# A change to a kernel

A Trainium2 kernel in raw Bass. Each change is traced through the code before it is run; then its result is given, and at the end why.

## The inputs

From the reference program:

~~~python
D_MODEL = 1024
BATCH = 1
SEQ = 256
DEPTH = 2
NORM_EPS = 1e-6
ROPE_THETA = 500000.0
A_HEADS = 4
A_HEAD_DIM = 64
A_WIDTH = A_HEADS * A_HEAD_DIM
A_DECAY_LORA = 64
A_ICLR_LORA = 64
A_GATE_LORA = 160
A_GN_EPS = 64e-5
A_SIZES = (A_WIDTH, A_WIDTH, A_WIDTH, A_DECAY_LORA, A_ICLR_LORA, A_GATE_LORA)
A_PROJ = sum(A_SIZES)
B_HEADS = 4
B_HEAD_DIM = 64
B_WIDTH = B_HEADS * B_HEAD_DIM
B_ROT_DIM = B_HEAD_DIM // 4
B_PATTERNS = ((128, 1), (512, 4), (2048, 16))
B_BLOCK = 128
B_PROJ = 3 * B_WIDTH
C_HEADS = 4
C_NOPE_DIM = 128
C_ROPE_DIM = 64
C_V_DIM = 128
C_Q_LORA = 256
C_KV_LORA = 128
C_WIDTH = C_HEADS * C_V_DIM
C_Q_BLOCK = 128
C_PROJ = C_Q_LORA + C_KV_LORA + C_ROPE_DIM
MIX_WIDTH = A_WIDTH + B_WIDTH + C_WIDTH
P_TOTAL = A_PROJ + B_PROJ + C_PROJ
D_FF = ((8 * D_MODEL + 767) // 768) * 256
GRID_W = 64
CTX_LEN = 256
N_MIXERS = 2
N_HEADS = 8
N_KV_HEADS = 2
HEAD_DIM = D_MODEL // N_HEADS
KV_REP = N_HEADS // N_KV_HEADS
Q_BLOCK = 128
WINDOW = 128
RMS_EPS = 1e-6
def setup_inputs(seed=0):
    out = dict(first_inputs(seed))
    for name, value in second_inputs(seed + 1).items():
        if name != "x":
            out[name + "_2"] = value
    return out
def setup_inputs(seed=0):
    import zlib
    import numpy as np
    out = dict(_drawn_inputs(seed))
    spreads = {}
    factors = {'a_decay_up': 4.263,
     'a_k_k': 5.293,
     'a_k_a': 4.251,
     'a_ln_w': 4.844,
     'a_ln_b': 4.436,
     'c_q_norm_g': 7.952,
     'c_kv_norm_g': 6.126,
     'norm1_gain_2': 8.0,
     'norm2_gain_2': 4.331,
     'q_norm_gain_2': 8.0,
     'k_norm_gain_2': 8.0,
     'attn_sinks_2': 8.0}
    for name, (base, spread) in spreads.items():
        noise = np.random.default_rng([zlib.crc32(name.encode()), seed]).standard_normal(out[name].shape)
        drawn = base * np.exp(spread * noise) if base else spread * noise
        out[name] = __import__('jax').numpy.asarray(drawn.astype(out[name].dtype))
    for name, factor in factors.items():
        out[name] = (out[name] * factor).astype(out[name].dtype)
    return out
~~~

## The kernel

This version passes the check below. Parts that the changes do not touch are left out, as marked.

~~~python
import math
from contextlib import ExitStack, contextmanager
import numpy as np
import concourse.bass as bass
from concourse import mybir
F32 = mybir.dt.float32
U32 = mybir.dt.uint32
I32 = mybir.dt.int32
ALU = mybir.AluOpType
ACT = mybir.ActivationFunctionType
AX = mybir.AxisListType.X
ds = bass.ds
P = 128
DEPTH = 2
SEQ = 256
# ... lines 16 to 38 left out
PEER_HEADS, TOPK, N_KEYS = 8, 16, 128
SLOTS = PEER_HEADS * TOPK
RING = 8
HALF = RING // 2
CTX_RING = 4
# ... lines 44 to 91 left out
    put("iota16", np.tile(np.arange(16), (P, 1)))
# ... lines 93 to 103 left out
class Names(dict):
    def __getattr__(self, name):
        return self[name]
# ... lines 107 to 110 left out
    def link(ins, sem=own):
# ... lines 112 to 116 left out
def stage(nc, names, buffers=()):
    with ExitStack() as ctx:
        own = nc.next_id()
        s = Names({n: ctx.enter_context(nc.semaphore(f"{n}_{own}")) for n in names.split()})
        b = Names({n: ctx.enter_context(nc.sbuf_tensor(f"{n}_{own}", shape, dt)) for n, shape, dt in buffers})
        with nc.Block() as block:
            yield block, s, b
        for n in names.split():
            nc.sync.sem_clear(s[n])
        nc.all_engine_barrier()
class WeightRing:
    def __init__(self, mem, groups):
        self.mem, self.groups = mem, groups
        self.count = []
        at = [0] * WSLOTS
        for g, parts in enumerate(groups):
            at[g % WSLOTS] += 16 * len(parts(None))
            self.count.append(at[g % WSLOTS])
        self.started = 0
# ... lines 136 to 165 left out
def first_groups(d):
# ... lines 167 to 169 left out
    def latent(l):
        def part(a, b):
# ... lines 172 to 202 left out
        def _(sp):
            sp.dma_start(m.c[:, :], d.consts).then_inc(s.loaded, 16)
            sp.wait_ge(s.loaded, 16)
        @block.vector
        def _(v):
            v.memset(m.vrow[:, :], 0.0).then_inc(s.cleared, 1)
# ... lines 209 to 211 left out
        def _(sp):
            sp.dma_start(b.rows[:, :, :], source.rearrange("(t p) f -> p t f", p=P)).then_inc(s.loaded, 16)
        @block.tensor
        def _(pe):
            pe.wait_ge(s.loaded, 16)
            for j in range(KT // 2):
                for k in range(2):
                    for t in range(TT):
                        f = (2 * j + k) * P
                        ins = pe.transpose(m.ps[:, j, (k * TT + t) * P:(k * TT + t + 1) * P],
                                           b.rows[:, t, f:f + P], m.ident)
                ins.then_inc(s.turned, 1)
        @block.scalar
        def _(act):
            for j in range(KT // 2):
                act.wait_ge(s.turned, j + 1)
                act.activation(out[:, 2 * j:2 * j + 2, :].rearrange("p k t -> p (k t)"), m.ps[:, j, :],
                               ACT.Copy).then_inc(s.copied, 1)
# ... lines 230 to 234 left out
        def _(sp):
            sp.dma_start(b.pos_i[:, :], d.positions[0].partition_broadcast(P)).then_inc(s.loaded, 16)
        @block.scalar
        def _(act):
            act.wait_ge(s.reduced, 1)
            act.activation(m.rope[:, :, :, :].rearrange("p a b t -> p (a b t)"),
                           b.angle[:, :, :, :].rearrange("p a b t -> p (a b t)"), ACT.Sin).then_inc(s.sin_done, 1)
# ... lines 242 to 266 left out
        def _(sp):
            for r, n, w, src in parts:
                sp.dma_start(m.vrow[r:r + n, 0:w], src).then_inc(s.rows_in, 16)
        @block.tensor
        def _(pe):
            pe.wait_ge(s.rows_in, 16 * len(parts))
            pe.transpose(m.ps[:, 0, 0:P], m.vrow[:, :], m.ident).then_inc(s.turned, 1)
        @block.scalar
        def _(act):
            act.wait_ge(s.turned, 1)
            act.activation(out[:, :], m.ps[:, 0, 0:P], ACT.Copy).then_inc(s.vec_done, 1)
NORM_SEMS = "squared summed root normed step_n rooted"
def norm_buffers(n):
    return [("sq", [P, KT, n], F32), ("rstd", [P, n], F32)]
# ... lines 281 to 283 left out
        ins = pe.matmul(m.ps[:, bank, 0:n], m.ones, b.sq[:, k, :], start=(k == 0), stop=(k == KT - 1))
# ... lines 285 to 299 left out
        for (src, c0, c1), (gain, shift) in zip(sources, gains):
# ... lines 301 to 319 left out
        def _(sp):
            ring.load(sp, G_IN, G_UQ + WSLOTS, l)
        @block.gpsimd
        def _(pool):
            rows.fetch(pool, "in_projection")
# ... lines 325 to 393 left out
        def _(pool):
            rows.fetch(pool, "rwkv")
# ... lines 396 to 629 left out
def attention(m, s, b, units, between=None):
# ... lines 631 to 633 left out
    def tensor(pe):
        def scores(i):
# ... lines 636 to 644 left out
        def turn(i):
# ... lines 646 to 697 left out
    def vector(v):
        link = chain(v, s.step_v)
        def top(i):
# ... lines 701 to 727 left out
def unit(pieces, keys, scale, values, dest, rows=slice(0, P), hide=None, count=None, sink=None):
    return Names(pieces=pieces, n_keys=keys, scale=scale, vals=values, dest=dest, rows=rows, hide=hide, seen=count,
                 sink=sink)
def latent_heads(nc, m, d, ring, l, b2, rows):
    sems = ("step_v sq_done sum_done root_done normed prod_done copied rope_in rope_done roped used")
    with stage(nc, sems, [("csq", [P, 3, SEQ], F32), ("crs", [P, 2, SEQ], F32), ("t1", [P, 2, SEQ], F32),
# ... lines 734 to 740 left out
        def _(sp):
            ring.load(sp, G_UQ + WSLOTS, G_OUT + WSLOTS, l)
        @block.gpsimd
        def _(pool):
            rows.fetch(pool, "latent_heads")
        @block.tensor
        def _(pe):
# ... lines 748 to 773 left out
            for h in range(4):
                ins = pe.matmul(m.ps[:, 3 + h // 2, (h % 2) * SEQ:(h % 2 + 1) * SEQ], ukv[:, h * 256:h * 256 + P],
                                m.ckv[:, :], start=True, stop=True)
                if h % 2:
                    ins.then_inc(s.prod_done, 1)
            for t in range(TT):
                pe.matmul(m.ps[:, 5 + t, :], m.ckv[:, t * P:(t + 1) * P],
                          ukv.rearrange("p (h e) -> p h e", h=4)[:, :, P:256], start=True, stop=True).then_inc(s.prod_done, 1)
            pe.wait_ge(s.prod_done, 7)
            pe.sem_inc(m.w_used, 1)
            pe.wait_ge(s.copied, 3)
# ... lines 785 to 787 left out
        def _(act):
# ... lines 789 to 794 left out
            for j in range(2):
                act.wait_ge(s.prod_done, j + 1)
                act.activation(flat(b2.cqn[:, 2 * j:2 * j + 2, :]), m.ps[:, 5 + j, :], ACT.Copy).then_inc(s.copied, 1)
            act.wait_ge(s.prod_done, 3)
            act.activation(flat(b2.cqr[:, :, :]), m.ps[:, 7, :], ACT.Copy).then_inc(s.copied, 1)
            for j in range(2):
                act.wait_ge(s.prod_done, 4 + j)
                act.activation(flat(b2.ckn[:, 2 * j:2 * j + 2, :]), m.ps[:, 3 + j, :], ACT.Copy).then_inc(s.copied, 1)
            for t in range(TT):
                act.wait_ge(s.prod_done, 6 + t)
                act.activation(b2.cv[:, t, :], m.ps[:, 5 + t, :], ACT.Copy).then_inc(s.copied, 1)
        @block.vector
        def _(v):
# ... lines 808 to 833 left out
            v.sem_inc(s.roped, 1)
# ... lines 835 to 855 left out
        def _(pool):
            rows.fetch(pool, "attention")
        @block.tensor
        def _(pe):
            tensor(pe)
        @block.scalar
        def _(act):
            scalar(act)
        @block.vector
        def _(v):
            vector(v)
            rows.take_rest(v, "attention")
def out_projection(nc, m, ring, l, group, src, targets, n, prefetch, rows=None):
    with stage(nc, "prod_done added") as (block, s, b):
        @block.sync
        def _(sp):
            ring.load_to(sp, prefetch) if l is None else ring.load(sp, prefetch[0], prefetch[1], l)
        if rows:
            @block.gpsimd
            def _(pool):
                rows.fetch(pool, "out_projection")
        @block.tensor
        def _(pe):
            for j in range(KT):
# ... lines 880 to 886 left out
                ins.then_inc(s.prod_done, 1)
                if j % 4 == 3:
                    pe.wait_ge(s.prod_done, j + 1)
                    pe.sem_inc(m.w_used, 1)
        @block.vector
        def _(v):
            for j in range(KT):
                v.wait_ge(s.prod_done, j + 1)
                for dst, c0, gate in targets:
                    ps = m.ps[:, j, c0:c0 + SEQ]
                    if gate is None:
                        v.tensor_tensor(dst[:, j, :], dst[:, j, :], ps, ALU.add).then_inc(s.added, 1)
                    else:
                        v.scalar_tensor_tensor(out=dst[:, j, :], in0=ps, scalar=gate(j), in1=dst[:, j, :],
                                               op0=ALU.mult, op1=ALU.add).then_inc(s.added, 1)
# ... lines 902 to 905 left out
def feed_forward(nc, m, ring, l, rows):
    with stage(nc, NORM_SEMS + " gu_done sig_done gated acted down_done added step_v",
# ... lines 908 to 912 left out
        def _(sp):
            ring.load(sp, G_OUT + 2 + WSLOTS, G_DOWN + ND, l)
        @block.gpsimd
        def _(pool):
            rows.fetch(pool, "feed_forward")
        @block.tensor
        def _(pe):
            norm_pe(pe, m, s, b, SEQ)
            pe.wait_ge(s.normed, KT)
            for j in range(FF_TILES):
# ... lines 923 to 933 left out
                if j % 2:
                    pe.wait_ge(s.gu_done, j + 1)
                    pe.sem_inc(m.w_used, 1)
            for gi in range(ND):
# ... lines 938 to 949 left out
                pe.sem_inc(m.w_used, 1)
        @block.scalar
        def _(act):
            norm_act(act, m, s, b, sources, SEQ)
            for j in range(FF_TILES):
                act.wait_ge(s.gu_done, j + 1)
                if j >= 4:
                    act.wait_ge(s.gated, j - 3)
                act.activation(b.sg[:, j % 4, :], m.ps[:, GU[j % 4], 0:SEQ], ACT.Sigmoid).then_inc(s.sig_done, 1)
        @block.vector
        def _(v):
# ... lines 961 to 969 left out
            for i in range(4):
                v.tensor_tensor(m.xT[:, 2 * i:2 * i + 2, :].rearrange("p k t -> p (k t)"),
                                m.xT[:, 2 * i:2 * i + 2, :].rearrange("p k t -> p (k t)"), m.ps[:, 2 + i, :],
                                ALU.add).then_inc(s.added, 1)
class ContextRows:
    SHARE = dict(in_projection=36, rwkv=52, latent_heads=8, attention=32, out_projection=16, feed_forward=112)
    def __init__(self, nc, m, d, l):
        self.nc, self.m, self.d, self.l = nc, m, d, l
        self.taken = 0
        at, self.until = 0, {}
        for name, n in self.SHARE.items():
            at += n
            self.until[name] = (at - n, at)
        assert self.until["attention"][1] == SLOTS and at == 2 * SLOTS
# ... lines 984 to 987 left out
            def _(sp):
                sp.dma_start(m.h_now[:, :], m.kept_h[ds(l, 1)].rearrange("o p f -> (o p) f")).then_inc(s.h_in, 16)
                sp.wait_ge(s.h_in, 16)
            @block.vector
            def _(v):
                v.tensor_copy(m.expert_now[:, :], m.ctx_expert[:, ds(l, 1), :].rearrange("p o k -> p (o k)")).then_inc(
                    s.ready, 1)
                v.tensor_copy(m.weight_now[:, :], m.ctx_weight[:, ds(l, 1), :].rearrange("p o k -> p (o k)")).then_inc(
                    s.ready, 1)
                v.memset(m.ctx_sum[:, :], 0.0).then_inc(s.ready, 1)
# ... lines 998 to 1009 left out
    def take(self, v, n):
        m = self.m
        for r in range(self.taken, min(self.taken + n, self.end_of_stage)):
            row, k = m.ctx_ring[:, r % CTX_RING, :], r % SLOTS
            v.wait_ge(m.ctx_row_in[r % CTX_RING], self.l * (2 * SLOTS // CTX_RING * 16) + 16 * (r // CTX_RING + 1))
# ... lines 1015 to 1017 left out
            else:
                v.wait_ge(m.ctx_used, r)
                v.scalar_tensor_tensor(out=m.ctx_sum[:, :], in0=row, scalar=m.weight_now[:, k:k + 1],
                                       in1=m.ctx_sum[:, :], op0=ALU.mult, op1=ALU.add).then_inc(m.ctx_used, 1)
# ... lines 1022 to 1028 left out
            def _(v):
                gelu_weights(v, chain(v, s.step_v), s, b.th[:, :], m.ctx_dots[:, :], m.weight_now[:, :], m.weight_now[:, :], 1)
            @block.scalar
            def _(act):
                gelu_tanh(act, s, b.th[:, :], 1)
# ... lines 1034 to 1037 left out
            def _(sp):
                sp.dma_start(m.kept_sum[ds(l, 1)].rearrange("o p f -> (o p) f"), m.ctx_sum[:, :]).then_inc(s.kept, 16)
                sp.wait_ge(s.kept, 16)
# ... lines 1041 to 1044 left out
def gelu_weights(v, link, s, th, dots, weight, out, turn):
# ... lines 1046 to 1049 left out
    v.wait_ge(s.tanh_out, turn)
    link(v.scalar_tensor_tensor(out=out, in0=th, scalar=1.0, in1=out, op0=ALU.add, op1=ALU.mult))
def gelu_tanh(act, s, th, turn):
    act.wait_ge(s.tanh_in, turn)
    act.activation(th, th, ACT.Tanh, scale=math.sqrt(2 / math.pi)).then_inc(s.tanh_out, 1)
# ... lines 1055 to 1064 left out
    rows = ContextRows(nc, m, d, l)
# ... lines 1066 to 1095 left out
    ring = WeightRing(m, first_groups(d))
# ... lines 1097 to 1102 left out
        def _(pe):
            norm_pe(pe, m, s, b, SEQ)
        @block.scalar
        def _(act):
            norm_act(act, m, s, b, [(m.xT, 0, SEQ)], SEQ)
        @block.vector
        def _(v):
            norm_dve(v, chain(v, s.step_v), m, s, b, m.xT, [(m.xT, 0, SEQ)],
                     [(lambda k: m.vcol(VEC1["final_norm_g"] + k), None)])
def write_out(nc, m, d):
    with stage(nc, "turned copied written", [("rows", [P, TT, D], F32)]) as (block, s, b):
        @block.tensor
        def _(pe):
            for t in range(TT):
                for j in range(2):
                    for k in range(4):
                        ins = pe.transpose(m.ps[:, 2 * t + j, k * P:(k + 1) * P],
                                           m.xT[:, 4 * j + k, t * P:(t + 1) * P], m.ident)
                    ins.then_inc(s.turned, 1)
        @block.scalar
        def _(act):
            for i in range(2 * TT):
                act.wait_ge(s.turned, i + 1)
                act.activation(b.rows[:, i // 2, (i % 2) * 512:(i % 2 + 1) * 512], m.ps[:, i, :], ACT.Copy).then_inc(
                    s.copied, 1)
        @block.sync
        def _(sp):
            for t in range(TT):
                sp.wait_ge(s.copied, 2 * t + 2)
                sp.dma_start(d.out[0, t * P:(t + 1) * P, :], b.rows[:, t, :]).then_inc(s.written, 16)
            sp.wait_ge(s.written, 16 * TT)
# ... lines 1134 to 1139 left out
        m.const = lambda n: m.c[:, CONST_AT[n][0]:CONST_AT[n][0] + CONST_AT[n][1]]
# ... lines 1141 to 1146 left out
        m.xT = sb("xT", [KT, SEQ])
# ... lines 1148 to 1171 left out
        def _(sp):
            sp.dma_start(m.sink[:, 0, :], d.attn_sinks_2[0].partition_broadcast(P)).then_inc(s.loaded, 16)
        @block.vector
        def _(v):
            v.wait_ge(s.loaded, 16)
            v.tensor_scalar(m.sink[:, 1, :], m.sink[:, 0, :], -1.0, None, ALU.mult).then_inc(s.negated, 1)
# ... lines 1178 to 1183 left out
def modulation(nc, m, ring, g0):
    with stage(nc, "sig_done silu_done prod_done copied turned step_v",
# ... lines 1186 to 1188 left out
        def _(sp):
            ring.load_to(sp, g0 + NG_ADA + WSLOTS)
        @block.scalar
        def _(act):
            act.activation(b.sig[:, :], cond, ACT.Sigmoid).then_inc(s.sig_done, 1)
            for g in range(NG_ADA):
                act.wait_ge(s.prod_done, g + 1)
                if g >= 2:
                    act.wait_ge(s.turned, g - 1)
                act.activation(b.row[:, g % 2, :], m.ps[0:2, g % 2, :], ACT.Copy).then_inc(s.copied, 1)
        @block.tensor
        def _(pe):
            pe.wait_ge(s.silu_done, 1)
            for g in range(NG_ADA + 1):
                if g < NG_ADA:
                    ring.landed(pe, g0 + g)
                    if g >= 2:
                        pe.wait_ge(s.copied, g - 1)
# ... lines 1207 to 1209 left out
                    ins.then_inc(s.prod_done, 1)
                    pe.wait_ge(s.prod_done, g + 1)
                    pe.sem_inc(m.w_used, 1)
                if g:
                    pe.wait_ge(s.copied, g)
# ... lines 1215 to 1217 left out
                    ins.then_inc(s.turned, 1)
        @block.vector
        def _(v):
# ... lines 1221 to 1224 left out
            v.wait_ge(s.turned, NG_ADA)
# ... lines 1226 to 1232 left out
LATENTS, CONTEXT = 0, 1
# ... lines 1234 to 1237 left out
def project_qkv(nc, m, ring, g0, parts, q_cols):
# ... lines 1239 to 1241 left out
    with stage(nc, NORM_SEMS + " prod_done sq_done sum_done root2 head_normed rope_done roped v_done v_copied step_v",
# ... lines 1243 to 1248 left out
        def _(sp):
            ring.load_to(sp, g0 + NG_QKV + WSLOTS)
        @block.tensor
        def _(pe):
            norm_pe(pe, m, s, b, N)
            pe.wait_ge(s.normed, len(parts) * KT)
            def project(j):
# ... lines 1256 to 1263 left out
                ins.then_inc(s.prod_done, 1)
                if j % 4 == 3:
                    pe.wait_ge(s.prod_done, j + 1)
                    pe.sem_inc(m.w_used, 1)
# ... lines 1268 to 1293 left out
            pe.sem_inc(m.w_used, 1)
        @block.scalar
        def _(act):
# ... lines 1297 to 1303 left out
            for j in range(T + 1):
                if j < T:
                    act.wait_ge(s.prod_done, j + 1)
# ... lines 1307 to 1336 left out
def second_attention(nc, m, kind):
    with stage(nc, ATT_SEMS, attention_buffers(SEQ + CTX)) as (block, s, b):
        n = CTX if kind == "context" else SEQ + CTX
        units = []
        for h in range(N_HEADS):
            g = h // (N_HEADS // N_KV)
            for t in range(TT):
                q = slice(t * P, (t + 1) * P)
# ... lines 1345 to 1351 left out
        def _(pe):
            tensor(pe)
        @block.scalar
        def _(act):
            scalar(act)
# ... lines 1357 to 1365 stand in the diff
        def _(sp):
            sp.dma_start(b.subk[:, :, :], d.peer_sub_keys_2[i].rearrange("s k e -> k s e")).then_inc(s.keys_in, 16)
            ring.load_to(sp, g0 + NG_PQ + WSLOTS)
        @block.tensor
        def _(pe):
            pe.wait_ge(s.keys_in, 16)
            for half in range(2):
                ins = pe.transpose(m.ps[:, 6, half * P:(half + 1) * P], b.subk[:, half, :], m.ident)
            ins.then_inc(s.keys_turned, 1)
            norm_pe(pe, m, s, b, SEQ)
            pe.wait_ge(s.normed, KT)
            def project(j):
                if j % 4 == 0:
                    ring.landed(pe, g0 + j // 4)
                if j >= 4:
                    pe.wait_ge(s.copied, j - 3)
# ... lines 1382 to 1385 left out
                ins.then_inc(s.prod_done, 1)
                if j % 4 == 3:
                    pe.wait_ge(s.prod_done, j + 1)
                    pe.sem_inc(m.w_used, 1)
            def score(j):
                pe.wait_ge(s.copied, j + 1)
                if j == 0:
                    pe.wait_ge(s.keys_copied, 1)
                    pe.wait_ge(s.root, 1)
                if j % 2 == 0 and j >= 4:
                    pe.wait_ge(s.scores_copied, j // 2 - 1)
# ... lines 1397 to 1400 left out
                ins.then_inc(s.scores_done, 1)
# ... lines 1402 to 1406 left out
            for t in range(2 * TT):
                if t >= 2:
                    pe.wait_ge(s.h_copied, t - 1)
# ... lines 1410 to 1412 left out
                ins.then_inc(s.turned, 1)
        @block.scalar
        def _(act):
            act.wait_ge(s.keys_turned, 1)
            act.activation(b.subT[:, :, :].rearrange("p z k -> p (z k)"), m.ps[:, 6, 0:256], ACT.Copy).then_inc(s.keys_copied, 1)
            norm_act(act, m, s, b, sources, SEQ)
            for j in range(T + 2):
                if j < T:
                    act.wait_ge(s.prod_done, j + 1)
                    if j >= 4:
                        act.wait_ge(s.scores_done, j - 3)
                    act.activation(b.pq[:, j % 4, :], m.ps[:, j % 4, 0:SEQ], ACT.Copy).then_inc(s.copied, 1)
                if j >= 3 and j % 2:
                    h = (j - 3) // 2
                    act.wait_ge(s.scores_done, 2 * h + 2)
                    act.activation(m.scores[:, :, 2 * h:2 * h + 2, :].rearrange("p t z k -> p z t k"),
                                   m.ps[:, 6 + h % 2, :].rearrange("p (z t k) -> p z t k", z=2, t=TT),
                                   ACT.Copy).then_inc(s.scores_copied, 1)
            for t in range(2 * TT):
# ... lines 1432 to 1533 stand in the diff
    assert NB == 2
    with stage(nc, "row_used staged half_open step_v tanh_in tanh_out acc_done turned added routed " + ROUTE_SEMS,
               [("ring", [P, RING, D], F32), ("stage_idx", [P, RING], U32), ("dots", [P, SLOTS], F32),
                ("w", [P, SLOTS], F32), ("th", [P, SLOTS], F32), ("acc", [P, 2, D], F32)] + ROUTE_BUFFERS) as (block, s, b):
# ... lines 1538 to 1540 left out
        def _(pool):
            def fetch(blk, part, h, at, staged):
                pool.tensor_copy(b.stage_idx[:, h * HALF:(h + 1) * HALF], m.expert[:, blk, at]).then_inc(s.staged, 1)
                pool.wait_ge(s.staged, staged)
                pool.sem_inc(s.half_open, 1)
# ... lines 1546 to 1549 left out
            for blk in range(NB):
                for part in range(2):
                    base = (2 * blk + part) * ITER
                    first = 0
                    if blk and part == 0:
                        pool.wait_ge(s.routed, 1)
                    if base == 0:
                        for h in range(2):
                            fetch(0, 0, h, slice(h * HALF, (h + 1) * HALF), h + 1)
                        first = 1
                    with pool.Fori(first, ITER) as it:
                        for h in range(2):
                            pool.wait_ge(s.row_used, it * RING + (base * RING + h * HALF - HALF))
                            fetch(blk, part, h, ds(it * RING + h * HALF, HALF), it * 2 + (base * 2 + h + 1))
# ... lines 1564 to 1570 stand in the diff
                if part == 0:
                    v.scalar_tensor_tensor(out=b.ring[:, j, :], in0=b.ring[:, j, :], scalar=1.0, in1=m.htok[:, blk, :],
                                           op0=ALU.mult, op1=ALU.mult, accum_out=b.dots[:, at]).then_inc(s.row_used, 1)
                else:
                    v.wait_ge(s.row_used, it * RING + (base * RING + j - 1))
                    acc = b.acc[:, j % 2, :]
                    v.scalar_tensor_tensor(out=acc, in0=b.ring[:, j, :], scalar=b.w[:, at], in1=acc, op0=ALU.mult,
                                           op1=ALU.add).then_inc(s.row_used, 1)
            for blk in range(NB):
                for part in range(2):
                    base = (2 * blk + part) * ITER
                    if part:
                        v.wait_ge(s.row_used, base * RING)
                        if blk:
                            v.wait_ge(s.added, blk)
# ... lines 1586 to 1593 left out
                    else:
                        with v.Fori(0, ITER) as it:
                            for j in range(RING):
                                take(blk, part, base, it, j)
                if blk == 0:
                    v.sem_inc(s.routed, 1)
                v.wait_ge(s.row_used, (2 * blk + 2) * SLOTS)
                link(v.tensor_tensor(b.acc[:, 0, :], b.acc[:, 0, :], b.acc[:, 1, :], ALU.add), s.acc_done)
                res, c0, z = blocks[blk]
                v.wait_ge(s.turned, blk + 1)
                for k in range(KT):
                    ins = v.scalar_tensor_tensor(out=res[:, k, c0:c0 + P], in0=m.ps[:, k // 4, (k % 4) * P:(k % 4 + 1) * P],
                                                 scalar=m.mod[:, G2 + k, z:z + 1], in1=res[:, k, c0:c0 + P],
                                                 op0=ALU.mult, op1=ALU.add)
                    if k < KT - 1:
                        link(ins)
# ... lines 1610 to 1618 stand in the diff
                pe.wait_ge(s.acc_done, blk + 1)
                if blk:
                    pe.wait_ge(s.added, blk)
                for k in range(KT):
                    ins = pe.transpose(m.ps[:, k // 4, (k % 4) * P:(k % 4 + 1) * P], b.acc[:, 0, k * P:(k + 1) * P], m.ident)
                ins.then_inc(s.turned, 1)
    m.rows_before += 2 * NB * ITER * 16
PRELUDE = [(0, "ada_w_2"), (0, "w_qkv_2"), (0, "w_o_2"), (0, "peer_w_q_2")]
LATENT_PARTS = PRELUDE[1:] + [(1, "ada_w_2"), (1, "w_qkv_2"), (1, "w_o_2"), (1, "peer_w_q_2")]
def context_first(nc, m, d):
    with ExitStack() as ctx:
        sb = lambda n, shape, dt=F32: ctx.enter_context(nc.sbuf_tensor(n, [P] + shape, dt))
        m.cT, m.hT = sb("cT_first", [KT, CTX]), sb("hT_first", [KT, CTX])
        m.qT, m.kT, m.vtok = sb("qT_first", [N_HEADS, CTX]), sb("kT_first", [N_KV, CTX]), sb("vtok_first", [TT, 256])
        m.scores, m.htok = sb("scores_first", [TT, 2 * PEER_HEADS, N_KEYS]), sb("htok_first", [TT, D])
        m.expert, m.weight = m.ctx_expert, m.ctx_weight
        ring = WeightRing(m, second_groups(d, PRELUDE))
        second_vectors(nc, m, d, 0)
        turn_rows(nc, m, d.ctx_2[0], m.cT)
        modulation(nc, m, ring, 0)
        g = NG_ADA
        project_qkv(nc, m, ring, g, [(m.cT, CONTEXT)], CTX)
        second_attention(nc, m, "context")
# ... lines 1642 to 1649 stand in the diff
                sp.dma_start(m.kept_k, m.kT[:, :, :]).then_inc(s.kept, 16)
                sp.dma_start(m.kept_v, m.vtok[:, :, :]).then_inc(s.kept, 16)
                sp.dma_start(m.kept_c, m.cT[:, :, :]).then_inc(s.kept, 16)
                sp.dma_start(m.kept_h.rearrange("t p f -> p t f"), m.htok[:, :, :]).then_inc(s.kept, 16)
                sp.wait_ge(s.kept, 64)
        ring.clear(nc)
def gate(m, part, z):
    return lambda j: m.mod[:, part + j, z:z + 1]
def context_back(nc, m):
    with stage(nc, "loaded sums_in turned added step_v", [("sums", [P, TT, D], F32)]) as (block, s, b):
        @block.sync
        def _(sp):
            sp.dma_start(b.sums[:, :, :], m.kept_sum.rearrange("t p f -> p t f")).then_inc(s.sums_in, 16)
            sp.dma_start(m.cT[:, :, :], m.kept_c).then_inc(s.loaded, 16)
            sp.dma_start(m.kT[:, :, SEQ:SEQ + CTX], m.kept_k).then_inc(s.loaded, 16)
            sp.dma_start(m.vtok[:, TT:2 * TT, :], m.kept_v).then_inc(s.loaded, 16)
            sp.wait_ge(s.loaded, 48)
        @block.tensor
        def _(pe):
            pe.wait_ge(s.sums_in, 16)
            for j in range(KT // 2):
                for k in range(2):
                    for t in range(TT):
                        f = (2 * j + k) * P
                        ins = pe.transpose(m.ps[:, j, (k * TT + t) * P:(k * TT + t + 1) * P], b.sums[:, t, f:f + P], m.ident)
                ins.then_inc(s.turned, 1)
        @block.vector
        def _(v):
            v.wait_ge(s.loaded, 48)
            for k in range(KT):
                v.wait_ge(s.turned, k // 2 + 1)
                v.scalar_tensor_tensor(out=m.cT[:, k, :], in0=m.ps[:, k // 2, (k % 2) * SEQ:(k % 2 + 1) * SEQ],
                                       scalar=gate(m, G2, CONTEXT)(k), in1=m.cT[:, k, :], op0=ALU.mult,
                                       op1=ALU.add).then_inc(s.added, 1)
def second_block(nc, m, d):
    with ExitStack() as ctx:
        sb = lambda n, shape, dt=F32: ctx.enter_context(nc.sbuf_tensor(n, [P] + shape, dt))
        N = SEQ + CTX
        m.cT, m.hT = sb("cT", [KT, SEQ]), sb("hT", [KT, N])
        m.sink, m.latent = sb("sink", [2, N_HEADS]), sb("latent", [4, SEQ])
        m.htok = sb("htok", [TT, D])
        m.expert, m.weight = sb("expert", [TT, SLOTS], U32), sb("weight", [TT, SLOTS])
        m.row_in = [ctx.enter_context(nc.semaphore(f"row_in{j}")) for j in range(RING)]
        m.rows_before = 0
        ring = WeightRing(m, second_groups(d, LATENT_PARTS))
        with stage(nc, "loaded") as (block, s, b):
            @block.sync
            def _(sp):
                ring.load_to(sp, WSLOTS)
                sp.dma_start(m.latent[:, :, :], d.latent).then_inc(s.loaded, 16)
                sp.wait_ge(s.loaded, 16)
        load_sinks(nc, m, d)
        g = 0
        for i in range(DEPTH):
# ... lines 1704 to 1708 left out
            with ExitStack() as att:
                sba = lambda nm, shape: att.enter_context(nc.sbuf_tensor(f"{nm}_{i}", [P] + shape, F32))
                m.qT, m.kT, m.vtok = sba("qT", [N_HEADS, SEQ]), sba("kT", [N_KV, N]), sba("vtok", [N // P, 256])
                if i == 0:
                    context_back(nc, m)
                project_qkv(nc, m, ring, g, [(m.xT, LATENTS)] + ([(m.cT, CONTEXT)] if i else []), SEQ)
                g += NG_QKV
                second_attention(nc, m, "window" if i else "global")
# ... lines 1717 to 1725 stand in the diff
          "ada_w_2 ada_b_2 norm1_gain_2 norm2_gain_2 w_qkv_2 q_norm_gain_2 k_norm_gain_2 w_o_2 attn_sinks_2 peer_w_q_2 "
          "peer_sub_keys_2 peer_u_2 peer_v_2").split()
def kernel(**inputs):
    import numpy as _np
# ... lines 1730 to 1733 left out
    arrays, d = {}, Names()
    for name in INPUTS + ["consts", "latent"]:
        a = CONSTS if name == "consts" else LATENT if name == "latent" else _np.ascontiguousarray(inputs[name])
        arrays[f"in_{name}"] = a
        d[name] = nc.dram_tensor(f"in_{name}", a.shape, _mybir.dt.from_np(a.dtype), kind="ExternalInput").ap()
# ... lines 1739 to 1742 left out
~~~

## The check

Each version is built for the chip and then run in the instruction-level simulator with its race detector on. The run must end, and the outputs must be finite and agree with the reference within bounds. A version can fail by a data race, a semaphore race, a deadlock, NaN or inf, wrong values, a read of memory that it has not written, or a refusal by the build. The simulator fills memory that was never written with NaN and refuses most reads of bytes that still belong to an earlier tile.

## Change 1, to the kernel above

~~~diff
--- before.py
+++ after.py
@@ -1357,9 +1357,116 @@
         @block.vector
         def _(v):
             vector(v)
-def peer_queries(nc, m, d, ring, g0, i, source, z):
-    with stage(nc, NORM_SEMS + " keys_in keys_turned keys_copied prod_done copied scores_done scores_copied turned h_copied step_v",
-               norm_buffers(SEQ) + [("subk", [P, 2, P], F32), ("subT", [P, 2, P], F32), ("pq", [P, 4, SEQ], F32)]) as (block, s, b):
+ROUTE_SEMS = "step_r shifted exped"
+ROUTE_BUFFERS = [("left", [P, 2, 256], F32), ("val", [P, 2 * PEER_HEADS, TOPK], F32), ("idx", [P, 2 * PEER_HEADS, TOPK], U32),
+                 ("idxf", [P, 2 * PEER_HEADS, TOPK], F32), ("cand", [P, PEER_HEADS, 256], F32),
+                 ("top", [P, PEER_HEADS, TOPK], F32), ("pos", [P, PEER_HEADS, TOPK], U32), ("ab", [P, 2, SLOTS], U32),
+                 ("abf", [P, 2, SLOTS], F32), ("pick", [P, 2, SLOTS], F32), ("tot", [P, PEER_HEADS], F32)]
+class Route:
+    STEPS = 26
+    def __init__(self, v, m, s, b, i, blk, clock, turn=0):
+        self.v, self.m, self.s, self.b, self.i, self.blk, self.turn = v, m, s, b, i, blk, turn
+        self.clock = clock
+    def pace(self, ins, lag=0):
+        self.clock[0] += 1
+        ins.then_inc(self.s.step_r, 1)
+        if self.clock[0] > lag:
+            self.v.wait_ge(self.s.step_r, self.clock[0] - lag)
+    def best16(self, rows):
+        v, left = self.v, [self.b.left[:, n, 0:row.shape[-1]] for n, (_, _, row) in enumerate(rows)]
+        for val, idx, row in rows:
+            self.pace(v.max(out=val[:, 0:8], in_=row), 1)
+        for val, idx, row in rows:
+            self.pace(v.max_index(out=idx[:, 0:8], in_max=val[:, 0:8], in_values=row), 1)
+        for (val, idx, row), rest in zip(rows, left):
+            self.pace(v.match_replace(out=rest, in_to_replace=val[:, 0:8], in_values=row, imm_value=-3.0e38), 1)
+        for (val, idx, row), rest in zip(rows, left):
+            self.pace(v.max(out=val[:, 8:16], in_=rest), 1)
+        for (val, idx, row), rest in zip(rows, left):
+            self.pace(v.max_index(out=idx[:, 8:16], in_max=val[:, 8:16], in_values=rest), 1)
+    @staticmethod
+    def heads_needed(n):
+        if n < 8:
+            return 2 * (n // 4) + 1 + min(n % 4, 1)
+        if n < 12:
+            return 4
+        return 2 * (n // 4 - 1) + 1 + min(n % 4, 1) if n < 20 else PEER_HEADS
+    def step(self, n):
+        if n < 8:
+            self.two_heads(n // 4, n % 4)
+        elif n < 12:
+            self.experts(0, n - 8)
+        elif n < 20:
+            self.two_heads(n // 4 - 1, n % 4)
+        elif n == 20:
+            self.shift()
+        elif n < 25:
+            self.experts(1, n - 21)
+        else:
+            self.weights()
+    def two_heads(self, q, n):
+        v, m, b = self.v, self.m, self.b
+        H = slice(2 * q, 2 * q + 2)
+        grid = [P, 2, TOPK, TOPK]
+        if n < 2:
+            j = 4 * q + 2 * n
+            self.best16([(b.val[:, r, :], b.idx[:, r, :], m.scores[:, self.blk, r, :]) for r in (j, j + 1)])
+        elif n == 2:
+            v.wait_ge(self.s.step_r, self.clock[0])
+            val = b.val[:, 4 * q:4 * q + 4, :].rearrange("p (h z) k -> p h z k", z=2)
+            self.pace(v.tensor_tensor(b.cand[:, H, :].rearrange("p h (a c) -> p h a c", a=TOPK),
+                                      val[:, :, 0, :].unsqueeze(3).broadcast_to(grid),
+                                      val[:, :, 1, :].unsqueeze(2).broadcast_to(grid), ALU.add))
+        else:
+            self.best16([(b.top[:, h, :], b.pos[:, h, :], b.cand[:, h, :]) for h in (2 * q, 2 * q + 1)])
+    def shift(self):
+        v, b = self.v, self.b
+        v.wait_ge(self.s.step_r, self.clock[0])
+        self.pace(v.tensor_copy(b.tot[:, :], b.top[:, :, 0]))
+        self.pace(v.tensor_tensor(b.top[:, :, :], b.top[:, :, :],
+                                  b.tot[:, :].unsqueeze(2).broadcast_to([P, PEER_HEADS, TOPK]), ALU.subtract))
+        v.sem_inc(self.s.shifted, 1)
+    def experts(self, g, n):
+        v, m, b = self.v, self.m, self.b
+        G = PEER_HEADS // 2
+        H, S = slice(G * g, G * (g + 1)), slice(G * TOPK * g, G * TOPK * (g + 1))
+        grid = [P, G, TOPK, TOPK]
+        if n == 0:
+            v.wait_ge(self.s.step_r, self.clock[0])
+            pos = b.pos[:, H, :].rearrange("p h k -> p (h k)")
+            self.pace(v.tensor_scalar(b.ab[:, 0, S], pos, 4, None, ALU.logical_shift_right))
+            self.pace(v.tensor_scalar(b.ab[:, 1, S], pos, 15, None, ALU.bitwise_and))
+            self.pace(v.tensor_copy(b.abf[:, :, S], b.ab[:, :, S]))
+            self.pace(v.tensor_copy(b.idxf[:, 2 * G * g:2 * G * (g + 1), :], b.idx[:, 2 * G * g:2 * G * (g + 1), :]))
+        elif n < 3:
+            half = n - 1
+            one_hot = b.cand[:, H, :].rearrange("p h (k a) -> p (h k) a", a=TOPK)
+            eq = b.cand[:, H, :].rearrange("p h (k a) -> p h k a", a=TOPK)
+            idx = b.idxf[:, 2 * G * g:2 * G * (g + 1), :].rearrange("p (h z) k -> p h z k", z=2)
+            self.pace(v.tensor_tensor(one_hot, b.abf[:, half, S].unsqueeze(2).broadcast_to([P, G * TOPK, TOPK]),
+                                      m.const("iota16").unsqueeze(1).broadcast_to([P, G * TOPK, TOPK]), ALU.is_equal))
+            self.pace(v.tensor_tensor(eq, eq, idx[:, :, half, :].unsqueeze(2).broadcast_to(grid), ALU.mult))
+            self.pace(v.tensor_reduce(b.pick[:, half, S], one_hot, AX, ALU.add))
+        else:
+            self.pace(v.scalar_tensor_tensor(out=b.pick[:, 0, S], in0=b.pick[:, 0, S], scalar=float(N_KEYS),
+                                             in1=b.pick[:, 1, S], op0=ALU.mult, op1=ALU.add))
+            self.pace(v.tensor_scalar(m.expert[:, self.blk, S], b.pick[:, 0, S], float(self.i * N_KEYS * N_KEYS), None,
+                                      ALU.add))
+    def weights(self):
+        v, m, b = self.v, self.m, self.b
+        v.wait_ge(self.s.exped, self.turn + 1)
+        self.pace(v.tensor_reduce(b.tot[:, :], b.top[:, :, :], AX, ALU.add))
+        self.pace(v.reciprocal(b.tot[:, :], b.tot[:, :]))
+        self.pace(v.tensor_tensor(m.weight[:, self.blk, :].rearrange("p (h k) -> p h k", h=PEER_HEADS), b.top[:, :, :],
+                                  b.tot[:, :].unsqueeze(2).broadcast_to([P, PEER_HEADS, TOPK]), ALU.mult))
+def route_exp(act, s, b, turn=0):
+    act.wait_ge(s.shifted, turn + 1)
+    act.activation(b.top[:, :, :], b.top[:, :, :], ACT.Exp).then_inc(s.exped, 1)
+def peer_queries(nc, m, d, ring, g0, i, source, z, routed):
+    own = [(f"{n}{blk}", shape, dt) for blk in routed for n, shape, dt in ROUTE_BUFFERS]
+    with stage(nc, NORM_SEMS + " keys_in keys_turned keys_copied prod_done copied scores_done scores_copied turned h_copied step_v "
+               + ROUTE_SEMS, own + norm_buffers(SEQ) + [("subk", [P, 2, P], F32), ("subT", [P, 2, P], F32), ("pq", [P, 4, SEQ], F32)]) as (block, s, b):
+        rb = {blk: Names({n: b[f"{n}{blk}"] for n, _, _ in ROUTE_BUFFERS}) for blk in routed}
         sources = [(source, 0, SEQ)]
         T = 2 * PEER_HEADS
         @block.sync
@@ -1432,102 +1539,17 @@
                 act.wait_ge(s.turned, t + 1)
                 act.activation(m.htok[:, t // 2, (t % 2) * 512:(t % 2 + 1) * 512], m.ps[:, 4 + t % 2, :],
                                ACT.Copy).then_inc(s.h_copied, 1)
+            for n, blk in enumerate(routed):
+                route_exp(act, s, rb[blk], n)
         @block.vector
         def _(v):
             norm_dve(v, chain(v, s.step_v), m, s, b, m.hT, sources, [modulated(m, 1, SH2, z)])
-ROUTE_SEMS = "step_r shifted exped"
-ROUTE_BUFFERS = [("left", [P, 2, 256], F32), ("val", [P, 2 * PEER_HEADS, TOPK], F32), ("idx", [P, 2 * PEER_HEADS, TOPK], U32),
-                 ("idxf", [P, 2 * PEER_HEADS, TOPK], F32), ("cand", [P, PEER_HEADS, 256], F32),
-                 ("top", [P, PEER_HEADS, TOPK], F32), ("pos", [P, PEER_HEADS, TOPK], U32), ("ab", [P, 2, SLOTS], U32),
-                 ("abf", [P, 2, SLOTS], F32), ("pick", [P, 2, SLOTS], F32), ("tot", [P, PEER_HEADS], F32)]
-class Route:
-    STEPS = 25
-    def __init__(self, v, m, s, b, i, blk, turn=0, before=0):
-        self.v, self.m, self.s, self.b, self.i, self.blk, self.turn = v, m, s, b, i, blk, turn
-        self.done = before
-    def pace(self, ins, lag=0):
-        self.done += 1
-        ins.then_inc(self.s.step_r, 1)
-        if self.done > lag:
-            self.v.wait_ge(self.s.step_r, self.done - lag)
-    def best16(self, rows):
-        v, left = self.v, [self.b.left[:, n, 0:row.shape[-1]] for n, (_, _, row) in enumerate(rows)]
-        for val, idx, row in rows:
-            self.pace(v.max(out=val[:, 0:8], in_=row), 1)
-        for val, idx, row in rows:
-            self.pace(v.max_index(out=idx[:, 0:8], in_max=val[:, 0:8], in_values=row), 1)
-        for (val, idx, row), rest in zip(rows, left):
-            self.pace(v.match_replace(out=rest, in_to_replace=val[:, 0:8], in_values=row, imm_value=-3.0e38), 1)
-        for (val, idx, row), rest in zip(rows, left):
-            self.pace(v.max(out=val[:, 8:16], in_=rest), 1)
-        for (val, idx, row), rest in zip(rows, left):
-            self.pace(v.max_index(out=idx[:, 8:16], in_max=val[:, 8:16], in_values=rest), 1)
-    def step(self, n):
-        v, m, s, b, blk = self.v, self.m, self.s, self.b, self.blk
-        grid = [P, PEER_HEADS, TOPK, TOPK]
-        one_hot = b.cand[:, :, :].rearrange("p h (k a) -> p (h k) a", a=TOPK)
-        if n < 8:
-            self.best16([(b.val[:, j, :], b.idx[:, j, :], m.scores[:, blk, j, :]) for j in (2 * n, 2 * n + 1)])
-        elif n == 8:
-            v.wait_ge(s.step_r, self.done)
-            val = b.val[:, :, :].rearrange("p (h z) k -> p h z k", z=2)
-            self.pace(v.tensor_tensor(b.cand[:, :, :].rearrange("p h (a c) -> p h a c", a=TOPK),
-                                      val[:, :, 0, :].unsqueeze(3).broadcast_to(grid),
-                                      val[:, :, 1, :].unsqueeze(2).broadcast_to(grid), ALU.add))
-        elif n < 13:
-            self.best16([(b.top[:, h, :], b.pos[:, h, :], b.cand[:, h, :]) for h in (2 * n - 18, 2 * n - 17)])
-        elif n == 13:
-            v.wait_ge(s.step_r, self.done)
-            self.pace(v.tensor_copy(b.tot[:, :], b.top[:, :, 0]))
-            self.pace(v.tensor_tensor(b.top[:, :, :], b.top[:, :, :],
-                                      b.tot[:, :].unsqueeze(2).broadcast_to([P, PEER_HEADS, TOPK]), ALU.subtract))
-            v.sem_inc(s.shifted, 1)
-        elif n == 14:
-            pos = b.pos[:, :, :].rearrange("p h k -> p (h k)")
-            self.pace(v.tensor_scalar(b.ab[:, 0, :], pos, 4, None, ALU.logical_shift_right))
-            self.pace(v.tensor_scalar(b.ab[:, 1, :], pos, 15, None, ALU.bitwise_and))
-        elif n == 15:
-            self.pace(v.tensor_copy(b.abf[:, :, :], b.ab[:, :, :]))
-        elif n == 16:
-            self.pace(v.tensor_copy(b.idxf[:, :, :], b.idx[:, :, :]))
-        elif n < 23:
-            half, part = (n - 17) // 3, (n - 17) % 3
-            if part == 0:
-                self.pace(v.tensor_tensor(one_hot, b.abf[:, half, :].unsqueeze(2).broadcast_to([P, SLOTS, TOPK]),
-                                          m.const("iota16").unsqueeze(1).broadcast_to([P, SLOTS, TOPK]), ALU.is_equal))
-            elif part == 1:
-                eq = b.cand[:, :, :].rearrange("p h (k a) -> p h k a", a=TOPK)
-                idx = b.idxf[:, :, :].rearrange("p (h z) k -> p h z k", z=2)
-                self.pace(v.tensor_tensor(eq, eq, idx[:, :, half, :].unsqueeze(2).broadcast_to(grid), ALU.mult))
-            else:
-                self.pace(v.tensor_reduce(b.pick[:, half, :], one_hot, AX, ALU.add))
-        elif n == 23:
-            self.pace(v.scalar_tensor_tensor(out=b.pick[:, 0, :], in0=b.pick[:, 0, :], scalar=float(N_KEYS),
-                                             in1=b.pick[:, 1, :], op0=ALU.mult, op1=ALU.add))
-            self.pace(v.tensor_scalar(m.expert[:, blk, :], b.pick[:, 0, :], float(self.i * N_KEYS * N_KEYS), None, ALU.add))
-        else:
-            v.wait_ge(s.exped, self.turn + 1)
-            self.pace(v.tensor_reduce(b.tot[:, :], b.top[:, :, :], AX, ALU.add))
-            self.pace(v.reciprocal(b.tot[:, :], b.tot[:, :]))
-            self.pace(v.tensor_tensor(m.weight[:, blk, :].rearrange("p (h k) -> p h k", h=PEER_HEADS), b.top[:, :, :],
-                                      b.tot[:, :].unsqueeze(2).broadcast_to([P, PEER_HEADS, TOPK]), ALU.mult))
-def route_exp(act, s, b, turn=0):
-    act.wait_ge(s.shifted, turn + 1)
-    act.activation(b.top[:, :, :], b.top[:, :, :], ACT.Exp).then_inc(s.exped, 1)
-def peer_route(nc, m, i, blocks):
-    with stage(nc, ROUTE_SEMS, ROUTE_BUFFERS) as (block, s, b):
-        @block.scalar
-        def _(act):
-            for n in range(len(blocks)):
-                route_exp(act, s, b, n)
-        @block.vector
-        def _(v):
-            done = 0
-            for n, blk in enumerate(blocks):
-                route = Route(v, m, s, b, i, blk, n, done)
-                for step in range(Route.STEPS):
-                    route.step(step)
-                done = route.done
+            clock = [0]
+            routes = [Route(v, m, s, rb[blk], i, blk, clock, n) for n, blk in enumerate(routed)]
+            for n in range(Route.STEPS):
+                v.wait_ge(s.scores_copied, Route.heads_needed(n))
+                for route in routes:
+                    route.step(n)
 def peer_experts(nc, m, d, i, blocks):
     NB = len(blocks)
     ITER = SLOTS // RING
@@ -1564,7 +1586,7 @@
         @block.vector
         def _(v):
             link = chain(v, s.step_v)
-            route = Route(v, m, s, b, i, 1)
+            route = Route(v, m, s, b, i, 1, [0])
             def take(blk, part, base, it, j):
                 v.wait_ge(m.row_in[j], it * 16 + (row0 + base * 16 + 16))
                 at = ds(it * RING + j, 1)
@@ -1610,9 +1632,9 @@
                 link(ins, s.added)
         @block.scalar
         def _(act):
+            gelu_tanh(act, s, b.th[:, :], 1)
             route_exp(act, s, b)
-            for blk in range(NB):
-                gelu_tanh(act, s, b.th[:, :], blk + 1)
+            gelu_tanh(act, s, b.th[:, :], 2)
         @block.tensor
         def _(pe):
             for blk in range(NB):
@@ -1642,8 +1664,7 @@
         g += NG_QKV
         out_projection(nc, m, ring, None, g, m.hT, [(m.cT, 0, gate(m, G1, CONTEXT))], CTX, g + NG_O + WSLOTS)
         g += NG_O
-        peer_queries(nc, m, d, ring, g, 0, m.cT, CONTEXT)
-        peer_route(nc, m, 0, [0, 1])
+        peer_queries(nc, m, d, ring, g, 0, m.cT, CONTEXT, [0, 1])
         with stage(nc, "kept") as (block, s, b):
             @block.sync
             def _(sp):
@@ -1717,9 +1738,8 @@
                 out_projection(nc, m, ring, None, g, m.hT, [(m.xT, 0, gate(m, G1, LATENTS))], SEQ, g + NG_O + WSLOTS)
                 g += NG_O
             with nc.sbuf_tensor(f"scores_{i}", [P, TT, 2 * PEER_HEADS, N_KEYS], F32) as m.scores:
-                peer_queries(nc, m, d, ring, g, i, m.xT, LATENTS)
+                peer_queries(nc, m, d, ring, g, i, m.xT, LATENTS, [0])
                 g += NG_PQ
-                peer_route(nc, m, i, [0])
                 peer_experts(nc, m, d, i, [(m.xT, 0, LATENTS), (m.xT, P, LATENTS)])
 INPUTS = ("x positions attn_norm_g w_in a_mu a_w0 a_decay_up a_a0 a_iclr_up a_gate_up a_k_k a_k_a a_r_k a_ln_w a_ln_b "
           "c_q_norm_g c_kv_norm_g c_w_uq c_w_ukv w_out ffn_norm_g ffn_w_gate ffn_w_up ffn_w_down final_norm_g c_2 ctx_2 c_ctx_2 "
~~~

### Trace

1. Hunks in order.
 - Constants, `Route` and `route_exp` move above `peer_queries`. `STEPS` goes from 25 to 26. The count becomes a shared list `clock`. Steps are regrouped into `two_heads`, `experts`, `shift` and `weights`.
 - `peer_queries` takes `routed`. Its stage gains `step_r shifted exped` and one set of `ROUTE_BUFFERS` per block.
 - Its scalar program ends with `route_exp` per block, and its vector program with 26 steps per block behind `scores_copied`.
 - `peer_route` goes.
 - `peer_experts` builds its route with `[0]`, and its scalar order becomes tanh, exp, tanh.
 - The callers pass `[0, 1]` and `[0]`.

2. Are all steps mapped? n=0..3 is `two_heads(0, 0..3)` and n=4..7 is q=1. n=8..11 is `experts(0, 0..3)`. n=12 gives 12//4-1 = 2 and n=16 gives 3. n=20 is `shift`, n=21..24 is `experts(1, 0..3)` and n=25 is `weights`. Rows j = 4q+2n and j+1 cover 0..15 once, and grid heads 2q, 2q+1 cover 0..7.

3. Is each score row copied before it is read? ScalarE copies rows 2h, 2h+1 for both blocks at j=3,5,..,17 (h=0..7), and each copy increments `scores_copied`. `heads_needed(0)`=1 for rows 0,1. n=1 gives 2 for rows 2,3. n=4 gives 3 (rows 4,5) and n=5 gives 4. n=12 gives 2·2+1 = 5 for rows 8,9, n=13 gives 6, n=16 gives 7 and n=17 gives 8 for rows 14,15. The intermediate n=8..11 need 4, already passed. No read outruns its copy, since the increment rides on the activation itself.

4. VectorE read-after-write. The Trainium skill's VectorE page says the drain does not make a same-engine read safe, so `pace` must. Count `best16` from clock 0:
 - Instructions 1,2 are max, 3,4 max_index, 5,6 match_replace, 7,8 max and 9,10 max_index. After instruction c the wait is c-1.
 - 3 reads what 1 wrote, and the wait after 2 was for 1. 4 reads 2, and the wait after 3 was for 2.
 - 7 reads `left` from 5, with 5 waited after 6. 8 reads `left` from 6, with 6 waited after 7.
 - 9 reads 7, waited after 8. 10 reads 8, waited after 9.

5. Does the interleaving of two blocks weaken this? Block 1 uses its own `rb[1]` and continues at 11..20. Both share `step_r` and `clock`, so every wait is a count of all increments issued so far minus the lag. Block 0 at n=1 starts at 21 and rewrites `left[0]` at 25. Its last reader was 9, long waited. With one block the rewrite is 15 against reader 9, also waited.

6. The transition into n=2 begins `v.wait_ge(self.s.step_r, self.clock[0])`, so all `val` is complete. The grid add is paced with lag 0, so `cand` is complete for n=3. `experts(.,0)` and `shift` begin with the same full wait, and the instructions inside `experts`, `shift` and `weights` have lag 0. Going from n=3 to n=4 leaves one instruction unwaited, the max_index into `pos`; the next `best16` touches other `val` and `idx` rows, and `left[1]` is rewritten only at its sixth instruction.

7. Overwriting `cand`: `experts(0)` writes one-hots over heads 0..3 after n=7 has finished their `pos` and `top`. Later n=14 writes heads 4,5 and n=18 heads 6,7. `experts(1)` overwrites heads 4..7 after n=19. No head is reused while still needed.

8. Shapes for g=1: H=4:8 and S=64:128. `one_hot` is [P,64,16], and `abf[:, half, S]` broadcasts to [P,64,16], as does iota16. `idxf[:, 8:16, :]` becomes [P,4,2,16]; its half is [P,4,16], broadcast to [P,4,16,16], equal to `eq`. The reduction gives [P,64], matching `pick[:, half, S]`. For the grid, `val[:, 4q:4q+4]` gives [P,2,2,16], and both broadcasts reach [P,2,16,16]. `ab` and `abf` are written for S by two shifts/masks and one copy before use. Integer ops keep their former dtypes.

9. ScalarE in `peer_queries`: `route_exp` n=0 waits `shifted` ≥1 and n=1 waits ≥2. Vector's step 20 does shift for block 0, then block 1, each `sem_inc` behind a lag-0 wait on the subtract. Could exp touch `top` while vector uses it? Between n=20 and n=25 only `experts(1)` runs, reading `pos`, `idx`, `cand`. `weights` waits `exped` ≥ turn+1, which sits on the activation. That closes both directions.

10. Can it lock? Vector finishes `norm_dve`, which supplies `normed`, before it waits on scores. The printed PE waits are on `keys_in`, `normed`, `copied`, `keys_copied`, `root`, `scores_copied`, `h_copied` and its own `prod_done`. None depends on a route step. ScalarE reaches `route_exp` only after all copies, so vector gets `scores_copied`=8 first. No cycle.

11. `peer_experts` scalar order. Formerly `shift` was step 13 and now it is 20. The lines that call `route.step` are left out. ITER is 128/8 = 16, so one step per ring iteration puts 20 in part 1, iteration 4, after `gelu_weights` for block 0, which needs tanh 1. The new order tanh, exp, tanh meets exactly that sequence: `tanh_in` 1, `shifted` 1, `exped` 1 at step 25, `tanh_in` 2. The old order there would have locked. Would a denser schedule lock? If step 25 fell within part 0, vector would wait `exped` while ScalarE waits `tanh_in`. The 26 steps fit 32 iterations at one each, but the call itself is not printed; nor is a possible use of the old attribute `done`. This remains the residual uncertainty.

12. In `peer_experts` the clock starts at 0 with a fresh `step_r`. `m.expert[:, 1]` is complete before `v.sem_inc(s.routed, 1)`, since its last add is lag 0 and `pool.wait_ge(s.routed, 1)` guards the fetch.

13. Removed stage `peer_route`: its block end gave ordering from score copies to routing, now given by `scores_copied`. Consumers of `expert` and `weight` stand in later stages behind `all_engine_barrier`. All final writes are paced with lag 0.

14. Names: the semaphore string has a space before `ROUTE_SEMS`, with no repeat among its 19 names. Buffers `left0`, `left1` and so on are unique, and `rb` maps them back to the plain names.

15. Space per partition. One route set: 2048+3·1024+8192+2·512+3·1024+32 = 17440. The `peer_queries` rest: 9216+1024+1024+4096 = 15360. Latent case: 32800, under the 59968 of `peer_experts` (42528+17440) in the same scope, which fits already. Context case: 50240 over local tensors of 53248 gives 103488. `second_block` with `peer_experts` holds 55360+59968 = 115328. The outer tensors live during the context are not all printed, so that total cannot be formed.

16. Weighing: no fault is found in the printed lines. The riskiest new access is VectorE reading `m.scores` while ScalarE still fills later heads, closed by `v.wait_ge(s.scores_copied, Route.heads_needed(n))`. The remaining risks are the unseen step schedule in `peer_experts` and context-stage space. The forecast is a pass.

Verdict before the run: it passes the check (chance of passing: 86 in 100).

### Result

The version passed the check.

## Why change 1 passed

A near version deadlocked:

~~~text
DeadlockException: Deadlock detected!
simulate(): machine quiescent with 25 timeline(s) still parked — deadlock:
  core 0 I-10545: parked on SemWait { wait: SyncWait { sync_type: semaphore, id: 225, ant_name: Some("tanh_out_9781"), wait_mode: sem_ge_imm, wait_value: Some(1), wait_reg: None }, receive_overhead_ns: 7 }
  core 0 I-11265: parked on SemWait { wait: SyncWait { sync_type: semaphore, id: 219, ant_name: Some("shifted_9781"), wait_mode: sem_ge_imm, wait_value: Some(1), wait_reg: None }, receive_overhead_ns: 8 }
[cut]
~~~

From that version to this one:

~~~diff
--- before.py
+++ after.py
@@ -1633,7 +1633,7 @@
         @block.scalar
         def _(act):
+            gelu_tanh(act, s, b.th[:, :], 1)
             route_exp(act, s, b)
-            for blk in range(NB):
-                gelu_tanh(act, s, b.th[:, :], blk + 1)
+            gelu_tanh(act, s, b.th[:, :], 2)
         @block.tensor
         def _(pe):
~~~

The likeliest break was the ScalarE order in `peer_experts`. The old `Route` shifted at `n == 13`; the new one shifts at `n == 20` of 26 steps. One part of a block has ITER = 128/8 = 16 iterations. At one route step per iteration (the calling lines are left out) the shift moves from part 0 of block 0 into part 1. The first `gelu_weights`, whose result part 1 reads through `b.w`, then comes before it.

ScalarE runs its program in order, so its waits must follow VectorE's order. The new lines do: `gelu_tanh(act, s, b.th[:, :], 1)`, then `route_exp(act, s, b)`, then `gelu_tanh(act, s, b.th[:, :], 2)`.

The near version kept `route_exp` first. Its message shows one wait on `tanh_out_9781` ≥ 1, which is `v.wait_ge(s.tanh_out, turn)` in `gelu_weights`, and one on `shifted_9781` ≥ 1, which is `act.wait_ge(s.shifted, turn + 1)`. Each engine waited for what the other would issue later. The rule comes from the code and is confirmed by the message.

In `peer_queries`, `v.wait_ge(s.scores_copied, Route.heads_needed(n))` keeps score reads behind their copies, and a separate route set per block keeps the interleaved blocks apart. The simulator pass settles nothing about the chip.

The trace in hindsight. The forecast was right. Step 11 decided it: it placed step 20 in part 1, iteration 4, saw that the first tanh comes earlier, and stated that "The old order there would have locked". The near run shows exactly that pair of waits. Step 11 rested on a guess of one route step per iteration, since the calling lines are left out; the result settles that this schedule does not lock and that no leftover use of `done` stops the build. Step 15 left the context total open; the pass settles that it fits. Recounted and holding: `heads_needed` 1, 2, 3, 4, 5, 6, 7, 8; 19 semaphore names; 17440, 15360, 32800, 50240, 53248, 103488, 59968 and 115328 bytes. One clause is false, without effect on the forecast: step 13 credits the block end of `peer_route` with ordering the score copies before the routing. In the old code the copies stood in `peer_queries`, so the end of that stage gave this order; the end of `peer_route` ordered the routing before its consumers.

To carry over. When steps of work woven into a loop are regrouped, find which loop part each signalling step now falls in, and compare the order of signals and waits with the partner engine's program order: the two engines must not each wait for what the other would issue later.
